# A change to a kernel

A Trainium2 kernel in raw Bass. Each change is traced through the code before it is run; then its result is given, and at the end why.

## The inputs

From the reference program:

~~~python
D_MODEL = 1024
BATCH = 1
SEQ = 512
DEPTH = 2
CHUNK = 64
N_MIXERS = 2
HEAD_SIZE = 64
N_HEADS = D_MODEL // HEAD_SIZE
D_FF = 4 * D_MODEL
CONV_WIDTH = 3
D_DECAY_LORA = 64
D_AAA_LORA = 64
D_MV_LORA = 32
D_GATE_LORA = 160
N_CONV_LAYERS = (DEPTH + 1) // 2
N_RWKV_LAYERS = DEPTH // 2
N_VRES = max(N_RWKV_LAYERS - 1, 0)
N_MOD = 6
NORM_EPS = 1e-6
GN_EPS = 64e-5
DEPTH_2 = 1
N_MEM = 256
RET_HEADS = 4
RET_DV = D_MODEL // 2 // RET_HEADS
RET_DK = RET_DV // 2
RET_QK_W = RET_HEADS * RET_DK
RET_V_W = RET_HEADS * RET_DV
DIFF_HEADS = 4
DIFF_DH = D_MODEL // 2 // DIFF_HEADS // 2
DIFF_DV = 2 * DIFF_DH
DIFF_QK_W = DIFF_HEADS * 2 * DIFF_DH
DIFF_V_W = DIFF_HEADS * DIFF_DV
MIX_W = RET_V_W + DIFF_V_W
IN_COLS = 2 * RET_QK_W + 2 * RET_V_W + 2 * DIFF_QK_W + DIFF_V_W
XATTN_HEADS = 4
XATTN_DH = D_MODEL // XATTN_HEADS
D_FF_2 = ((8 * D_MODEL // 3 + 127) // 128) * 128
RET_CHUNK = 128
Q_BLOCK = 128
ROPE_BASE = 10000.0
EPS = 1e-6
_drawn_inputs = setup_inputs
def setup_inputs(seed=0):
    out = dict(first_inputs(seed))
    for name, value in second_inputs(seed + 1).items():
        if name != "x":
            out[name + "_2"] = value
    return out
def setup_inputs(seed=0):
    import zlib
    import numpy as np
    out = dict(_drawn_inputs(seed))
    spreads = {}
    factors = {'rw_w1': 8.0,
     'rw_w2': 8.0,
     'rw_a0': 6.881,
     'rw_a1': 6.792,
     'rw_a2': 6.791,
     'rw_k_k': 2.892,
     'rw_ln_w': 6.559,
     'rw_ln_b': 8.0,
     'ffn1_norm_2': 6.202,
     'mix_norm_2': 3.218,
     'ret_out_norm_2': 8.0,
     'diff_lq1_2': 4.721,
     'diff_lk1_2': 8.0,
     'diff_out_norm_2': 25.355,
     'xattn_norm_2': 8.0,
     'mem_norm_2': 8.0,
     'ffn2_norm_2': 21.338,
     'final_norm_2': 8.016}
    for name, (base, spread) in spreads.items():
        noise = np.random.default_rng([zlib.crc32(name.encode()), seed]).standard_normal(out[name].shape)
        drawn = base * np.exp(spread * noise) if base else spread * noise
        out[name] = __import__('jax').numpy.asarray(drawn.astype(out[name].dtype))
    for name, factor in factors.items():
        out[name] = (out[name] * factor).astype(out[name].dtype)
    return out
~~~

## The kernel

This version passes the check below. Parts that the changes do not touch are left out, as marked.

~~~python
from contextlib import ExitStack
import math
from concourse import mybir
F32 = mybir.dt.float32
F32R = mybir.dt.float32r
U32 = mybir.dt.uint32
ALU = mybir.AluOpType
ACT = mybir.ActivationFunctionType
AX = mybir.AxisListType.X
MUL, ADD, SUB, MAXO = ALU.mult, ALU.add, ALU.subtract, ALU.max
VECS = ["g00", "g01", "g10", "g11", "final_g", "cw0", "cw1", "cw2",
        "mu0", "mu1", "mu2", "mu3", "mu4", "mu5", "w0", "a0", "k_k", "k_a", "r_k", "ln_w", "ln_b",
        "ffn1_norm", "mix_norm", "xattn_norm", "mem_norm", "ffn2_norm", "final_norm",
        "ret_norm", "diff_norm"]
VOFF = {n: 8 * i for i, n in enumerate(VECS)}
NRAW = 4
NSPLIT = 3
# ... lines 18 to 30 left out
DEPTH_K = {n: kc for n, _, _, kc in PROJ}
# ... lines 32 to 40 left out
WANT = pieces()
FIRST = {}
LAST = {}
for _u, _p in enumerate(WANT):
    FIRST.setdefault(_p[0], _u)
    LAST[_p[0]] = _u
HALT = FIRST["gw2"]
WHOLE = [u for n in ("da1", "ga1", "da2", "gb1") for u in range(FIRST[n], LAST[n] + 1)]
SPLIT = [u for u in range(len(WANT)) if u not in WHOLE]
SLOT = {u: (i - SPLIT.index(HALT)) % NSPLIT for i, u in enumerate(SPLIT)}
EARLIER = {u: SPLIT[i - NSPLIT] for i, u in enumerate(SPLIT) if i >= NSPLIT and not HALT <= u < HALT + NSPLIT}
POOLED = range(FIRST["w_in"] + 8, LAST["w_in"] + 1)
def steps(name):
    for u in range(FIRST[name], LAST[name] + 1):
        _, kind, a, k0, n = WANT[u]
        if kind == "m":
            mms = [(a, k0 + i, i) for i in range(n)]
            ended = [a] if k0 + n == DEPTH_K[name] else []
        else:
# ... lines 60 to 65 stand in the diff
        self.value = {}
        self.counted = False
        self.count = dict.fromkeys(sems, 0)
    def again(self):
        self.counted = True
        self.count = dict.fromkeys(self.sems, 0)
    def up(self, sem, *events, by=1):
        self.count[sem] += by
        for e in events:
            self.value[e] = (self.sems[sem], self.count[sem])
        return self.sems[sem], by
    def at(self, *event):
        return self.value[event] if self.counted else (None, 0)
class Waits:
# ... lines 80 to 82 left out
    def wait_ge(self, sem, value):
        if self.eng is not None and self.passed.get(sem.name, 0) < value:
            self.passed[sem.name] = value
            self.eng.wait_ge(sem, value)
class Counted:
    def then_inc(self, sem, by):
        return self
# ... lines 90 to 94 left out
class Banks:
# ... lines 96 to 100 left out
        self.before = {}
        self.held = set()
    def take(self, key, hold=False):
# ... lines 104 to 109 left out
        earlier, self.before[b], self.place[key] = self.before.get(b), key, b
        return b, earlier
    def take_two(self, key, hold=False):
# ... lines 113 to 116 left out
        earlier = [self.before[i] for i in (b, b + 1) if i in self.before]
        self.before[b] = self.before[b + 1] = key
        self.place[key] = b
# ... lines 120 to 122 left out
    def release(self, key, n=1):
        for i in range(n):
            self.held.discard(self.place[key] + i)
# ... lines 126 to 131 left out
def key_order():
    at = [[] for _ in range(25)]
    for f in range(8):
        at[f].append(("mix", 40 + f))
    for f, i in enumerate([1, 2, 4, 5, 7, 8, 9, 10]):
# ... lines 137 to 188 left out
SUMS = {"ret": HEADS[0:4], "diff": HEADS[4:7], "last": HEADS[7:8]}
SUMS_OF = {x: b for b, xs in SUMS.items() for x in xs}
FIRST_COL = {"ret": 0, "diff": 16, "last": 28}
# ... lines 192 to 194 left out
    at = [[] for _ in range(30)]
# ... lines 196 to 223 left out
    at[18] = [("out", 0), ("out", 1)] + at[18] + [("out", 2)] + [("spread", "diff", hh) for hh in range(3)]
# ... lines 225 to 238 left out
    at = [[] for _ in range(20)]
# ... lines 240 to 258 left out
def build(nc, D, out):
    ctx = ExitStack()
    with ctx:
# ... lines 262 to 269 left out
        S = Signals({n: ctx.enter_context(nc.semaphore("s_" + n)) for n in names})
        B = Banks()
        ps = ctx.enter_context(nc.psum_tensor("ps", [128, 8, 512], F32))
        X = sb("X", [128, 8, 512])
# ... lines 274 to 278 left out
        ones = sb("ones", [128, 128])
# ... lines 280 to 295 left out
        RG = SQ + 8192
        WK = RG + 40960
# ... lines 298 to 300 left out
        sqt = [sqa[:, 0], sqa[:, 1]]
        acc, rstd = sqa[:, 2], sqa[:, 3]
        raw_ = at_("raw", RG, [128, NRAW, 1024])
        WHs = at_("WHs", RG + 16384, [128, NSPLIT, 1024], F32R)
        WLs = at_("WLs", RG + 16384 + 4096 * NSPLIT, [128, NSPLIT, 1024], F32R)
        HH = at_("HH", WK, [128, 8, 512], F32R)
        HL = at_("HL", WK + 16384, [128, 8, 512], F32R)
# ... lines 308 to 317 left out
        ML = [at_("M%df" % i, WK + 32800 + 32768 * i, [128, 8, 512]) for i in range(2)]
        MW = {n: at_("M" + n, WK + o, [128, 8, 512]) for n, o in (("d", 49184), ("a", 65568), ("g", 81952))}
# ... lines 320 to 363 left out
        XF = X[:, :, :].rearrange("p f t -> p (f t)")
# ... lines 365 to 370 left out
        mA, mR, m1 = [over(msk[:, 64 * i:64 * i + 64], 4) for i in (0, 1, 3)]
# ... lines 372 to 395 left out
        h = lambda k: (HH[:, k], HL[:, k])
# ... lines 397 to 409 left out
        def taken(*key):
            return ps[:, B.place[key]]
        def taken_two(*key):
            return ps[:, B.place[key]:B.place[key] + 2]
        def odd(x, n):
            return x.rearrange("p (n two b) -> p n two b", two=2, b=n)[:, :, 1]
        def pe_program(pe, on):
            def bank(*key, hold=False):
                b, earlier = B.take(key, hold)
                if earlier is not None:
                    on.wait_ge(*S.at("free", *earlier))
                return ps[:, b]
            def bank_two(*key, hold=False):
                b, earlier = B.take_two(key, hold)
                for x in earlier:
                    on.wait_ge(*S.at("free", *x))
                return ps[:, b:b + 2]
# ... lines 427 to 435 stand in the diff
                on.wait_ge(*S.at("rec", tag))
                for c in range(col, col + 4):
                    w = r4[:, c:c + 1].to_broadcast([128, 128])
                    t = pe.matmul(o[:, 128 * (c - col):128 * (c - col) + 128], w, ident[:, :], start=True, stop=True)
                t.then_inc(*S.up("mm_norm", ("full", "rb", tag)))
# ... lines 441 to 459 stand in the diff
                        if events:
# ... lines 461 to 466 stand in the diff
                        after(u - FIRST[name])
            def turn(o, x, events, sem, cols=4):
                for j in range(cols):
                    t = pe.transpose(o[:, 128 * j:128 * j + 128], x(j), ident[:, :])
                t.then_inc(*S.up(sem, *events))
            on.wait_ge(*S.at("tables"))
            norm("a")
            dense("cw_in", h, lambda k: ("HL", "a", k))
            dense("cw_out", hm, lambda k: ("zlo", k))
            for layer in (0,):
                norm("m0")
                dense("mw1_0a", h, lambda k: ("HL", "m0", k))
                dense("mw2_0a", hm, lambda k: ("mlo", "mw1_0a", k))
                dense("mw1_0b", h, lambda k: ("HL", "m0", k))
                dense("mw2_0b", hm, lambda k: ("mlo", "mw1_0b", k))
# ... lines 482 to 485 left out
            def gates(name):
                w, o = raw(FIRST[name]), bank(name, 0)
                for k in range(8):
                    on.wait_ge(*S.at("xlo", 24 + k))
                    t = pe.matmul(o, w[:, 128 * k:128 * k + 128], MW["g"][:, k], start=k == 0, stop=k == 7)
                t.then_inc(*S.up("mm_dense", ("full", name, 0), ("used", FIRST[name])))
            dense("wv", xm(0), lambda k: ("xlo", k))
            w, o = raw(FIRST["da1"]), bank("da1", 0)
            for k in range(8):
                for p, x in enumerate("da"):
                    on.wait_ge(*S.at("xlo", 8 + 8 * p + k))
                    t = pe.matmul(o[half(p)], w[:, 128 * k + 64 * p:128 * k + 64 * p + 64], MW[x][:, k], start=k == 0, stop=k == 7)
            t.then_inc(*S.up("mm_dense", ("full", "da1", 0), ("used", FIRST["da1"])))
            gates("ga1")
            w = raw(FIRST["da2"])
            on.wait_ge(*S.at("inner", 0))
            on.wait_ge(*S.at("inner", 1))
            for m in range(8):
                for p, name in enumerate(("dw2", "aw2")):
                    o = bank(name, m)
                    t = pe.matmul(o, w[half(p), 128 * m:128 * m + 128], T64[half(p)], start=True, stop=True)
                    t.then_inc(*S.up("mm_dense", ("full", name, m), ("used", FIRST["da2"])))
            gates("gb1")
            def keys(i):
                for what, f in KEYS[i]:
                    if what == "sums":
                        o = bank("sums", f)
# ... lines 513 to 518 left out
                    if what == "spread":
                        o = bank("unit", f)
# ... lines 521 to 527 left out
            dense("wk", xm(0), lambda k: ("xlo", 32 + k), after=keys)
            dense("wr", xm(1), lambda k: ("xlo", 40 + k), after=lambda i: keys(i + 12))
            def ready(c, f):
                on.wait_ge(*S.at("l", f))
                on.wait_ge(*S.at("a2", f))
                on.wait_ge(*S.at("K2", f))
                on.wait_ge(*S.at("R", f))
# ... lines 535 to 698 left out
            def gate_out(m):
# ... lines 700 to 703 left out
                for k in range(2):
                    on.wait_ge(*S.at("lo", u + k))
# ... lines 706 to 710 left out
                t.then_inc(*S.up("mm_dense", ("full", "gw2", m), ("used", u), ("used", u + 1)))
            for x in SCAN:
# ... lines 713 to 725 left out
                if x[0] == "bonus" and x[2] == 1:
# ... lines 727 to 729 left out
                    pe.matmul(o, bones[:, :], sqt[f % 2], start=True, stop=True).then_inc(*S.up("mm_scan", ("full", "bonus", f)))
# ... lines 731 to 749 left out
            def norms_within(i):
                if i == 0:
# ... lines 752 to 756 left out
                    t.then_inc(*S.up("mm_norm", ("full", "norm", "fg2")))
# ... lines 758 to 764 left out
            def attend(what, *x):
# ... lines 766 to 821 left out
                if what == "sum":
# ... lines 823 to 827 left out
                    for c in range(4):
                        col = 4 * SUMS[batch].index(x) + c
# ... lines 830 to 833 left out
                if what == "spread":
                    batch = SUMS_OF[x]
                    col = FIRST_COL[batch] + 4 * SUMS[batch].index(x)
# ... lines 837 to 842 left out
                if what == "msum":
                    o = bank("norm", "mem")
                    on.wait_ge(*S.at("acc", "mem", 7))
                    for c in range(2):
                        t = pe.matmul(o[:, c:c + 1], acc[:, 128 * c:128 * c + 128], ones[:, 0:1], start=True, stop=True)
                    t.then_inc(*S.up("mm_norm", ("full", "norm", "mem")))
                if what == "mspread":
                    o = bank("rb", "mem", hold=True)
                    on.wait_ge(*S.at("rec", "mem"))
# ... lines 852 to 854 left out
                    t.then_inc(*S.up("mm_norm", ("full", "rb", "mem")))
                if what == "mend":
                    B.release(("rb", "mem"))
            def attend_in(first):
                def mid(i, place, places):
                    if i >= first and i - first + (18 if first == 0 else 0) < len(ATTENTION):
                        row = ATTENTION[i - first + (18 if first == 0 else 0)]
                        for j, x in enumerate(row):
                            if (j + 1) * places // (len(row) + 1) == place:
                                attend(*x)
# ... lines 865 to 872 left out
            def recall(what, n):
# ... lines 874 to 885 left out
                if what == "turn":
                    o = bank("xt", n)
                    on.wait_ge(*S.at("xshared", n))
                    turn(o, lambda j: EBx[:, n % 4, 128 * j:128 * j + 128], [("full", "xt", n)], "mm_attn", 2)
                if what == "read":
                    for e in range(2):
                        o = bank("xo", n, e)
# ... lines 893 to 900 left out
            def recall_in(first):
                def mid(i, place, places):
                    row = MEMORY[first + i]
                    for j, x in enumerate(row):
                        if (j + 1) * places // (len(row) + 1) == place:
                            recall(*x)
                return mid
            dense("wkv", lambda k: (MNs[:, 0, k], MNs[:, 1, k]), lambda k: ("mnlo", k), n=256, after=norm_beside)
            dense("wq", h, lambda k: ("HL", "xa", k), mid=recall_in(0))
            dense("wo", lambda k: (OX[0][:, k], OX[1][:, k]), lambda k: ("oxlo", k), mid=recall_in(8))
            ffn(2, "f2")
            norm("end")
        def act_program(act, on):
            weights = [0]
            warmed = [0]
            def ahead(u, limit):
                while weights[0] < min(u + AHEAD + 1, limit):
                    v = weights[0]
                    weights[0] += 1
                    if v in WHOLE:
                        continue
                    n = 128 * WANT[v][4]
                    on.wait_ge(*S.at("raw", v))
                    if v in EARLIER:
                        on.wait_ge(*S.at("used", EARLIER[v]))
# ... lines 926 to 932 left out
                    act.activation(WHs[:, SLOT[v], 0:n], raw_[:, v % NRAW, 0:n], ACT.Copy).then_inc(*S.up("w_hi", ("hi", v)))
# ... lines 934 to 938 left out
                    on.wait_ge(*S.at("warm", i - 1))
                act.activation(st[:, 7:8], eps6[:, 0:1], func).then_inc(*S.up("a_warm", ("warm", i)))
            def dense(name, evac=None, after=None):
                limit = HALT if FIRST[name] < HALT else len(WANT)
                for u, _, ended in steps(name):
                    ahead(u, limit)
                    if after:
                        after(u - FIRST[name])
                    for m in ended:
                        if evac:
                            evac(m)
            def root(tag):
                on.wait_ge(*S.at("full", "norm", tag))
                on.wait_ge(*S.at("eps"))
                act.activation(r4[:, 0:4], taken("norm", tag)[:, 0:4], ACT.Sqrt, scale=1.0 / 1024,
# ... lines 954 to 960 stand in the diff
            def norm_within(tag):
                def after(i):
                    if i == 0:
                        root(tag)
                    if i == 2:
                        spread(tag)
                return after
            def square(tag, f, src, n=512):
                if f >= 2:
                    on.wait_ge(*S.at("acc", tag, f - 2))
                act.activation(sqt[f % 2][:, 0:n], src, ACT.Square).then_inc(*S.up("a_norm", ("sq", tag, f)))
            def residual(name):
                def evac(m):
# ... lines 974 to 978 left out
                    on.wait_ge(*S.at("X", to, m))
                    square(tag, m, X[:, m])
                    if name in GAINS:
                        act.activation(HH[:, m], X[:, m], ACT.Identity,
                                       scale=gains(name)[:, m:m + 1]).then_inc(*S.up("a_in", ("HH", tag, m)))
                    if name == "mw2_1b":
                        if m:
                            on.wait_ge(*S.at("acc2", m - 1))
                        act.activation(r1, X[:, m], ACT.Square, scale=vc("final_g", m)).then_inc(*S.up("a_norm", ("sq2", m)))
                return evac
            def shifted(tag, layer, j, f):
                on.wait_ge(*S.at("t", tag, f))
                act.activation(HH[:, f], sqt[f % 2], ACT.Identity, bias=md(layer, j, f)).then_inc(*S.up("a_in", ("HH", tag, f)))
            on.wait_ge(*S.at("cb"))
            act.activation(sqt[0], cbc[:, 0:512], ACT.Sigmoid).then_inc(*S.up("a_norm", ("csig", 0)))
            act.activation(sqt[1], cbc[:, 512:1024], ACT.Sigmoid).then_inc(*S.up("a_norm", ("csig", 1)))
            on.wait_ge(*S.at("X", "x0", 7))
            for f in range(8):
                if f < 2:
                    on.wait_ge(*S.at("cs", f))
                square("a", f, X[:, f])
# ... lines 1000 to 1004 left out
            def conv(n):
                j, what = n // 3, n % 3
                if what == 0:
# ... lines 1008 to 1010 left out
                    act.activation(cg[j % 2], taken("cw_in", n), ACT.Copy).then_inc(*S.up("a_evac", ("cg", j), ("free", "cw_in", n)))
                if what == 2:
                    on.wait_ge(*S.at("zb", j))
                    act.activation(HM[:, 0, j], cv[j % 4], ACT.Copy).then_inc(*S.up("a_evac", ("zhi", j)))
            dense("cw_in", conv, lambda i: shifted("a", 0, 0, i + 2) if i < 6 else None)
            dense("cw_out", residual("cw_out"))
            def hidden(name):
                def evac(m):
                    on.wait_ge(*S.at("full", name, m))
                    if m >= 4:
                        on.wait_ge(*S.at("mlo", name, m - 4))
                    act.activation(tmp_[:, m % 4], taken(name, m), ACT.Relu).then_inc(*S.up("a_evac", ("relu", name, m), ("free", name, m)))
                    on.wait_ge(*S.at("relu", name, m))
                    act.activation(HM[:, 0, m], tmp_[:, m % 4], ACT.Square).then_inc(*S.up("a_evac", ("mhi", name, m)))
# ... lines 1025 to 1037 left out
            def mix_first(t):
# ... lines 1039 to 1041 left out
                if t // 8 == 4:
                    on.wait_ge(*S.at("used", LAST["wv"]))
                dst = ML[i][:, f] if t // 8 in (0, 4) else MW[i][:, f]
                act.activation(dst, H[:, f, 1:513], ACT.Identity,
                               scale=omu[:, 8 * mu + f:8 * mu + f + 1]).then_inc(*S.up("a_mix", ("mixa", t)))
            def mix_high(t):
                i, f = MIXES[t // 8][1], t % 8
                on.wait_ge(*S.at("mixb", t))
                act.activation(MX[i][0][:, f], ML[i][:, f], ACT.Copy).then_inc(*S.up("a_mix", ("xhi", t)))
# ... lines 1051 to 1066 left out
            def copied(name, key, dst):
                def evac(m):
                    if m % 2:
                        on.wait_ge(*S.at("full", name, m))
                        act.activation(dst[:, m], taken(name, m), ACT.Copy).then_inc(*S.up("a_evac", (key, m), ("free", name, m)))
                return evac
            def value(m):
                on.wait_ge(*S.at("full", "wv", m))
                act.activation(V[:, m], taken("wv", m), ACT.Copy).then_inc(*S.up("a_evac", ("V", m), ("free", "wv", m)))
# ... lines 1076 to 1095 left out
            for m in range(8):
                on.wait_ge(*S.at("full", "dw2", m))
                on.wait_ge(*S.at("kept"))
                act.activation(X[:, m], taken("dw2", m), ACT.Sigmoid, bias=vc("w0", m)).then_inc(*S.up("a_evac", ("sg", m), ("free", "dw2", m)))
# ... lines 1100 to 1102 left out
            def keys(i):
                for what, f in KEYS[i]:
                    if what == "mix":
                        mix_high(f)
                    if what == "ex":
                        on.wait_ge(*S.at("used", LAST["gb1"]))
                        on.wait_ge(*S.at("lc2", f))
                        act.activation(K[:, f], X[:, f], ACT.Exp, scale=-SC).then_inc(*S.up("a_mix", ("ex", f)))
# ... lines 1111 to 1123 left out
                    if what == "lead":
                        on.wait_ge(*S.at("used", LAST["wk"]))
                        on.wait_ge(*S.at("fc", f))
                        on.wait_ge(*S.at("ex", f))
                        act.activation(c64(L[:, f])[:, :, 1:64], c64(X[:, f])[:, :, 0:63], ACT.Exp, scale=SC).then_inc(*S.up("a_mix", ("l1", f)))
                        act.activation(L[:, f, 0:512:64], lmid[:, f, :], ACT.Exp, scale=-SC).then_inc(*S.up("a_mix", ("l0", f)))
                        on.wait_ge(*S.at("l1", f))
                        act.activation(X[:, f], X[:, f], ACT.Exp, scale=SC).then_inc(*S.up("a_mix", ("e", f)))
# ... lines 1132 to 1139 left out
            def moved(dst, src, *key, event):
                on.wait_ge(*S.at("full", *key))
                act.activation(dst, src, ACT.Copy).then_inc(*S.up("a_scan", event, ("free", *key)))
            def group(c, hf, part):
                g = 2 * c + hf
                if part == "w":
                    for u in range(2):
                        dst = Wkb[c % 3][half(u)].rearrange("p (q n) -> p q n", q=2)[:, :, 256 * hf:256 * hf + 256]
# ... lines 1148 to 1158 left out
            def through(c, u, part):
# ... lines 1160 to 1164 left out
                if part == "ls" and cc:
                    on.wait_ge(*S.at("full", "ys", cc))
                    for p in range(2):
                        act.activation(YT[half(p), :, 64 * cc:64 * cc + 64], by64(taken("ys", cc, p)[half(p)]),
                                       ACT.Copy).then_inc(*S.up("a_scan", ("ys", cc), ("free", "ys", cc, p)))
# ... lines 1170 to 1181 left out
            for x in SCAN:
                if x[0] == "norm":
                    group_norm(*x[1:])
                if x == ("gate_in",):
                    on.wait_ge(*S.at("Y", 2, 1))
                    for j in range(2):
                        on.wait_ge(*S.at("gk", j))
                        act.activation(GHs[:, 0, j], GH[:, j], ACT.Copy).then_inc(*S.up("a_scan", ("ghhi", j)))
# ... lines 1190 to 1205 left out
            for m in range(8):
# ... lines 1207 to 1209 left out
                act.activation(MX[0][0][:, m], YT[:, m], ACT.Copy).then_inc(*S.up("a_in", ("oghi", m)))
            dense("w_o", residual("w_o"))
            mlp(1)
            def norms_within(i):
                if i == 0:
                    root("fg")
                    on.wait_ge(*S.at("ms2"))
                    act.activation(r4[:, 4:8], r4[:, 4:8], ACT.Sqrt, scale=1.0 / 1024, bias=one).then_inc(*S.up("a_norm", ("root2",)))
# ... lines 1218 to 1222 left out
            def ffn(n, tag):
                waiting = []
                def finish():
                    j = waiting.pop(0)
                    on.wait_ge(*S.at("h3", n, j))
                    act.activation(HID[:, 0, j], pr[2 * (j % 4) + 1], ACT.Copy).then_inc(*S.up("a_in", ("hhi", n, j)))
                def evac(m):
# ... lines 1230 to 1235 left out
                    act.activation(sqt[j % 2], pr[2 * (j % 4)], ACT.Sigmoid).then_inc(*S.up("a_evac", ("sg", n, j)))
# ... lines 1237 to 1243 left out
            def attend(what, *x):
                if what == "vt":
                    k = x[0]
                    dst, c = (rvT, k - 4) if k < 8 else (dvT, k - 20)
                    on.wait_ge(*S.at("full", "turned", k))
                    act.activation(dst[:, :, 128 * c:128 * c + 128], q4(taken("turned", k)),
                                   ACT.Copy).then_inc(*S.up("a_attn", ("vt", k), ("free", "turned", k)))
# ... lines 1251 to 1253 left out
                if what == "store":
# ... lines 1255 to 1258 left out
                    act.activation(sqt[i % 2], taken("o", *x), ACT.Square).then_inc(*S.up("a_attn", ("squared", *x)))
                    if x[0] == "ret":
                        on.wait_ge(*S.at("full", "rs", 7 if x[1] < 2 else 15))
                    act.activation(so(*x), taken("o", *x), ACT.Copy).then_inc(*S.up("a_attn", ("stored", *x), ("free", "o", *x)))
# ... lines 1263 to 1285 left out
                if what == "turn":
# ... lines 1287 to 1293 left out
                    act.activation(atb[:, hh % 2, 0:i + 1, 128 * i:128 * i + 128],
                                   taken("dt", n)[:, 0:128 * (i + 1)].rearrange("p (j q) -> p j q", q=128),
                                   ACT.Copy).then_inc(*S.up("a_attn", ("atb", n), ("free", "dt", n)))
                if what == "root":
                    batch = x[0]
                    col, n = FIRST_COL[batch], 4 * len(SUMS[batch])
# ... lines 1300 to 1307 left out
                if what == "out":
# ... lines 1309 to 1311 left out
                    on.wait_ge(*S.at("used", LAST["w_in"]))
                    act.activation(HH[:, j], so(kind, hh), ACT.Copy,
                                   scale=1.0 if kind == "ret" else 1.0 - LAMBDA_INIT).then_inc(*S.up("a_attn", ("ohi", j)))
                if what == "msq":
                    f = x[0]
                    on.wait_ge(*S.at("mem"))
# ... lines 1318 to 1320 left out
                if what == "msum":
                    on.wait_ge(*S.at("full", "norm", "mem"))
                    act.activation(r4[:, 0:2], taken("norm", "mem")[:, 0:2], ACT.Sqrt, scale=1.0 / 1024,
                                   bias=one).then_inc(*S.up("a_norm", ("root", "mem"), ("free", "norm", "mem")))
                if what == "ml":
                    f = x[0]
                    on.wait_ge(*S.at("t", "mem", f))
                    on.wait_ge(*S.at("full", "o", "diff", 3))
                    act.activation(MNs[:, 0, f], MEM[:, f], ACT.Copy).then_inc(*S.up("a_in", ("mnhi", f)))
# ... lines 1330 to 1340 left out
            def norm_beside(i):
# ... lines 1342 to 1345 left out
                if 4 <= i < 12:
                    f = i - 4
                    on.wait_ge(*S.at("t", "xa", f))
                    act.activation(HH[:, f], sqt[f % 2], ACT.Copy).then_inc(*S.up("a_in", ("HH", "xa", f)))
            def key_value(m):
                if m % 2:
                    on.wait_ge(*S.at("full", "wkv", m))
                    o = KTm[:, m] if m < 8 else VFm[:, m - 8]
                    act.activation(o, taken("wkv", m)[:, 0:256], ACT.Copy).then_inc(*S.up("a_evac", ("kv", m), ("free", "wkv", m)))
            def recall(what, n):
                if what == "mv":
                    on.wait_ge(*S.at("full", "mv", n))
                    act.activation(MV[:, :, 128 * n:128 * n + 128], q2(taken("mv", n)[:, 0:256]),
                                   ACT.Copy).then_inc(*S.up("a_attn", ("MV", n), ("free", "mv", n)))
# ... lines 1360 to 1366 left out
                if what == "turn":
# ... lines 1368 to 1371 left out
                    act.activation(PTx[:, hh % 2, :, 128 * i:128 * i + 128], q2(taken("xt", n)[:, 0:256]),
                                   ACT.Copy).then_inc(*S.up("a_attn", ("ptx", n), ("free", "xt", n)))
                if what == "read":
                    for e in range(2):
                        on.wait_ge(*S.at("full", "xo", n, e))
                        act.activation(OX[0][:, 2 * n + e], taken("xo", n, e), ACT.Copy).then_inc(*S.up("a_attn", ("oxhi", 2 * n + e)))
# ... lines 1378 to 1387 left out
        def dve_program(dve, on):
            weights = [0]
            ada_next = [16]
            def ahead(u, limit):
                while weights[0] < min(u + AHEAD + 1, limit):
                    v = weights[0]
                    weights[0] += 1
                    if v in POOLED or v in WHOLE:
                        continue
                    s, n = SLOT[v], 128 * WANT[v][4]
                    on.wait_ge(*S.at("hi", v))
                    dve.tensor_tensor(WLs[:, s, 0:n], raw_[:, v % NRAW, 0:n], WHs[:, s, 0:n].bitcast(F32),
                                      SUB).then_inc(*S.up("w_lo", ("lo", v)))
            def dense(name, evac=None, after=None):
                limit = HALT if FIRST[name] < HALT else len(WANT)
                for u, _, ended in steps(name):
                    ahead(u, limit)
                    if after:
                        after(u - FIRST[name])
                    for m in ended:
# ... lines 1408 to 1416 left out
                if u >= 96:
                    return
                ada_next[0] += 1
                dot(u, ada[:, u % NADA])
                if u % 8 == 7:
                    dve.tensor_tensor(mod[:, u - 7:u + 1], mod[:, u - 7:u + 1], adab[:, u - 7:u + 1],
                                      ADD).then_inc(*S.up("v_mod", ("mod", u // 8)))
            def inverse(tag):
                on.wait_ge(*S.at("root", tag))
                dve.reciprocal(r4[:, 0:4], r4[:, 0:4]).then_inc(*S.up("v_norm", ("rec", tag)))
            def norm_within(tag):
                def after(i):
                    if i == 0:
# ... lines 1430 to 1435 stand in the diff
                else:
                    on.wait_ge(*S.at("acc", tag, f - 1))
                    dve.tensor_tensor(acc[:, 0:n], acc[:, 0:n], sqt[f % 2][:, 0:n], ADD).then_inc(*S.up("v_norm", ("acc", tag, f)))
            def residual(name):
                def evac(m):
                    of, to, tag = RESIDUAL[name]
                    on.wait_ge(*S.at("full", name, m))
                    if of in ("x0", "back"):
                        on.wait_ge(*S.at("X", of, 7))
                    else:
                        on.wait_ge(*S.at("X", of, m))
                    if isinstance(GATE[name], tuple):
                        on.wait_ge(*S.at("mod", 6 * GATE[name][0] + GATE[name][1]))
                    dve.scalar_tensor_tensor(out=X[:, m], in0=taken(name, m), scalar=gate(name, m), in1=X[:, m], op0=MUL,
                                             op1=ADD).then_inc(*S.up("v_evac", ("X", to, m), ("free", name, m)))
                    if tag:
                        add_square(tag, m)
                    if name in GAINS:
                        on.wait_ge(*S.at("HH", tag, m))
                        dve.scalar_tensor_tensor(out=HL[:, m], in0=X[:, m], scalar=gains(name)[:, m:m + 1], in1=HH[:, m].bitcast(F32),
                                                 op0=MUL, op1=SUB).then_inc(*S.up("v_in", ("HL", tag, m)))
                    if name == "mw2_1b":
                        on.wait_ge(*S.at("sq2", m))
                        if m == 0:
                            dve.tensor_copy(acc2, r1).then_inc(*S.up("v_norm", ("acc2", m)))
                        else:
                            on.wait_ge(*S.at("acc2", m - 1))
# ... lines 1463 to 1471 stand in the diff
                scaled(tag, f, sqt[f % 2], coef[:, f:f + 1])
            def shifted(tag, layer, j, f):
                on.wait_ge(*S.at("HH", tag, f))
                dve.scalar_tensor_tensor(out=HL[:, f], in0=sqt[f % 2], scalar=md(layer, j, f), in1=HH[:, f].bitcast(F32), op0=ADD,
                                         op1=SUB).then_inc(*S.up("v_in", ("HL", tag, f)))
            def coefficients(tag, layer, j, gname):
                on.wait_ge(*S.at("mod", 6 * layer + j))
                on.wait_ge(*S.at("mod", 6 * layer + j + 1))
                dve.scalar_tensor_tensor(out=coef[:, 0:8], in0=mod[:, layer * 48 + (j + 1) * 8:layer * 48 + (j + 2) * 8], scalar=1.0,
                                         in1=vc(gname, 0, 8), op0=ADD, op1=MUL).then_inc(*S.up("v_mod", ("coef", tag)))
                on.wait_ge(*S.at("coef", tag))
            dve.memset(ones[:, :], 1.0).then_inc(*S.up("v_const", ("ones",)))
            dve.memset(eps6[:, 0:1], 1e-6).then_inc(*S.up("v_const"))
            dve.memset(eps6[:, 1:2], 64e-5).then_inc(*S.up("v_const", ("eps",)))
            for i in range(2):
                on.wait_ge(*S.at("csig", i))
                dve.tensor_tensor(cbc[:, 512 * i:512 * i + 512], cbc[:, 512 * i:512 * i + 512], sqt[i],
# ... lines 1489 to 1492 left out
            def first(f):
                on.wait_ge(*S.at("vec"))
                for u in (8 + f, f):
                    dot(u, ada1[:, u])
                    dve.tensor_tensor(mod[:, u:u + 1], mod[:, u:u + 1], adab[:, u:u + 1], ADD).then_inc(*S.up("v_mod", ("col", u)))
                on.wait_ge(*S.at("col", 8 + f))
# ... lines 1499 to 1506 left out
            def conv(n):
# ... lines 1508 to 1513 left out
                if what == 1:
# ... lines 1515 to 1521 left out
                    if j >= 4:
                        on.wait_ge(*S.at("zlo", j - 4))
# ... lines 1524 to 1530 left out
                if what == 2:
# ... lines 1532 to 1534 left out
                    on.wait_ge(*S.at("zhi", j))
                    dve.tensor_tensor(HM[:, 1, j], cv[c], HM[:, 0, j].bitcast(F32), SUB).then_inc(*S.up("v_in", ("zlo", j)))
            dense("cw_in", conv, lambda i: first(i + 2) if i < 6 else ada_step())
            dense("cw_out", residual("cw_out"), ada_step)
            def hidden(name):
                def evac(m):
                    x = tmp_[:, m % 4]
                    on.wait_ge(*S.at("mhi", name, m))
                    dve.tensor_tensor(x, x, x, MUL).then_inc(*S.up("v_evac", ("t2", name, m)))
                    on.wait_ge(*S.at("t2", name, m))
                    dve.tensor_tensor(HM[:, 1, m], x, HM[:, 0, m].bitcast(F32), SUB).then_inc(*S.up("v_in", ("mlo", name, m)))
# ... lines 1546 to 1570 left out
            def mix_sum(t):
# ... lines 1572 to 1576 left out
                dve.scalar_tensor_tensor(out=x, in0=H[:, f, 0:512], scalar=vc("mu%d" % mu, f), in1=x, op0=MUL,
                                         op1=ADD).then_inc(*S.up("v_mix", ("mixb" if split else "xlo", t)))
            def mix_low(t):
                i, f = MIXES[t // 8][1], t % 8
                on.wait_ge(*S.at("xhi", t))
                dve.tensor_tensor(MX[i][1][:, f], ML[i][:, f], MX[i][0][:, f].bitcast(F32),
                                  SUB).then_inc(*S.up("v_mix", ("xlo", t)))
# ... lines 1584 to 1599 left out
            def copied(name, key, dst):
                def evac(m):
                    if m % 2 == 0:
                        on.wait_ge(*S.at("full", name, m))
                        dve.tensor_copy(dst[:, m], taken(name, m)).then_inc(*S.up("v_evac", (key, m), ("free", name, m)))
# ... lines 1605 to 1619 left out
            on.wait_ge(*S.at("used", LAST["da1"]))
# ... lines 1621 to 1627 left out
            on.wait_ge(*S.at("used", LAST["da2"]))
# ... lines 1629 to 1631 left out
            def keys(i):
                for what, f in KEYS[i]:
# ... lines 1634 to 1646 left out
                    if what == "factor":
                        on.wait_ge(*S.at("lc2", f))
                        dve.tensor_copy(fct[:, f, :], X[:, f, 63:512:64]).then_inc(*S.up("v_mix", ("fc", f)))
# ... lines 1650 to 1671 left out
            def receptance(m):
                on.wait_ge(*S.at("full", "wr", m))
                on.wait_ge(*S.at("e", m))
                dve.tensor_tensor(R[:, m], taken("wr", m), X[:, m], MUL).then_inc(*S.up("v_mix", ("R", m), ("free", "wr", m)))
# ... lines 1676 to 1679 left out
            def group(c, hf, part):
                g = 2 * c + hf
                T, Pm, XT = units(Tb[c % 3], hf), Pb[c % 2], XTb[c % 2]
                if part in ("pa", "pk"):
# ... lines 1684 to 1686 left out
                    if part == "pa":
                        on.wait_ge(*S.at("R", 7))
                        dve.tensor_tensor(fj(T), near, m1, MUL).then_inc(*S.up("v_scan", ("T0", c, hf)))
# ... lines 1690 to 1715 left out
            def through(c, u, part):
                cc = 2 * c + u
                Wk = Wkb[c % 3]
                if part == "ls" and cc:
                    for hf in range(2):
                        on.wait_ge(*S.at("w", c, hf, u))
                    for p in range(2):
                        on.wait_ge(*S.at("full", "ls", cc, p))
                        dst = Wk[half(u), 512 * p:512 * p + 512]
                        dve.tensor_tensor(dst, dst, taken("ls", cc, p)[half(u)], ADD).then_inc(*S.up("v_scan", ("wk", cc, p), ("free", "ls", cc, p)))
# ... lines 1726 to 1789 left out
            for m in range(8):
# ... lines 1791 to 1795 left out
                if m % 2 == 0:
                    on.wait_ge(*S.at("oghi", m))
                    dve.tensor_tensor(MX[0][1][:, m], YT[:, m], MX[0][0][:, m].bitcast(F32), SUB).then_inc(*S.up("v_in", ("oglo", m)))
            dense("w_o", residual("w_o"))
            on.wait_ge(*S.at("vec"))
            dve.tensor_tensor(fg1, vc("final_g", 0, 8), vc("ffn1_norm", 0, 8), MUL).then_inc(*S.up("v_norm", ("fg1",)))
            on.wait_ge(*S.at("fg1"))
            mlp(1)
            def norms_within(i):
                ra, rb = r4[:, 0:4], r4[:, 4:8]
# ... lines 1806 to 1808 left out
                    dve.tensor_tensor(rb, ra, ra, MUL).then_inc(*S.up("v_norm", ("rr",)))
# ... lines 1810 to 1815 left out
                    dve.tensor_tensor(rb, rb, ra, MUL).then_inc(*S.up("v_norm", ("rec", "fg2")))
# ... lines 1817 to 1853 left out
            def attend(what, *x):
# ... lines 1855 to 1910 left out
                if what == "root":
                    batch = x[0]
                    col, n = FIRST_COL[batch], 4 * len(SUMS[batch])
# ... lines 1914 to 2055 left out
        def sp_program(sp, on):
            def weights(first, last):
                for v in range(first, last):
# ... lines 2059 to 2061 left out
                    src = D[name][a, k] if kind != "m" else D[name][a, :, 128 * k:128 * (k + n)]
# ... lines 2063 to 2108 left out
def kernel(**inp):
# ... lines 2110 to 2207 left out
    for n, v in d.items():
        v = np.ascontiguousarray(v)
        arrays["in_" + n] = v
        D[n] = nc.dram_tensor("in_" + n, v.shape, mb.dt.from_np(v.dtype), kind="ExternalInput").ap()
    D["x_keep"] = nc.dram_tensor("x_keep", (128, 8, 512), mb.dt.float32, kind="Internal").ap()
# ... lines 2213 to 2217 left out
~~~

## The check

Each version is built for the chip and then run in the instruction-level simulator with its race detector on. The run must end, and the outputs must be finite and agree with the reference within bounds. A version can fail by a data race, a semaphore race, a deadlock, NaN or inf, wrong values, a read of memory that it has not written, or a refusal by the build. The simulator fills memory that was never written with NaN and refuses most reads of bytes that still belong to an earlier tile.

## Change 1, to the kernel above

~~~diff
--- before.py
+++ after.py
@@ -60,6 +60,7 @@
             mms = [(a * n + i, k0, i) for i in range(n)]
             ended = [m for m, _, _ in mms] if k0 == DEPTH_K[name] - 1 else []
         yield u, mms, ended
+HIGH = {"HL": "HH", "zlo": "zhi", "mlo": "mhi", "xlo": "xhi", "oglo": "oghi", "hlo": "hhi", "olo": "ohi", "mnlo": "mnhi", "oxlo": "oxhi"}
 class Signals:
     def __init__(self, sems):
         self.sems = sems
@@ -427,9 +428,12 @@
             def total(tag, src=acc):
                 o = bank("norm", tag)
                 on.wait_ge(*S.at("ones"))
-                on.wait_ge(*S.at("acc", tag, 7))
+                on.wait_ge(*S.at("acc", tag, 6))
                 for c in range(4):
-                    t = pe.matmul(o[:, c:c + 1], src[:, 128 * c:128 * c + 128], ones[:, 0:1], start=True, stop=True)
+                    pe.matmul(o[:, c:c + 1], src[:, 128 * c:128 * c + 128], ones[:, 0:1], start=c == 0, stop=False)
+                on.wait_ge(*S.at("sq", tag, 7))
+                for c in range(4):
+                    t = pe.matmul(o[:, c:c + 1], sqt[1][:, 128 * c:128 * c + 128], ones[:, 0:1], start=False, stop=c == 3)
                 t.then_inc(*S.up("mm_norm", ("full", "norm", tag)))
             def spread(tag, col=0):
                 o = bank("rb", tag)
@@ -441,19 +445,26 @@
             def norm(tag):
                 total(tag)
                 spread(tag)
+            def high(key):
+                return (HIGH[key[0]], *key[1:])
             def dense(name, x, ready, n=512, after=None, mid=None):
                 o = {}
                 for u, mms, ended in steps(name):
                     s = SLOT[u]
-                    on.wait_ge(*S.at("lo", u))
+                    apart = WANT[u][1] == "k" and not ended
+                    on.wait_ge(*S.at("hi", u))
                     for i, (m, k, c) in enumerate(mms):
                         if k == 0:
                             o[m] = bank(name, m, hold=True)[:, 0:n]
-                        on.wait_ge(*S.at(*ready(k)))
                         hi, lo = x(k)
                         w = slice(128 * c, 128 * c + 128)
+                        on.wait_ge(*S.at(*high(ready(k))))
                         pe.matmul(o[m], WHs[:, s, w], hi, start=k == 0, stop=False)
+                        if apart:
+                            continue
+                        on.wait_ge(*S.at(*ready(k)))
                         pe.matmul(o[m], WHs[:, s, w], lo, start=False, stop=False)
+                        on.wait_ge(*S.at("lo", u))
                         t = pe.matmul(o[m], WLs[:, s, w], hi, start=False, stop=k == DEPTH_K[name] - 1)
                         events = [("full", name, m)] if m in ended and k == DEPTH_K[name] - 1 else []
                         events += [("used", u)] if i == len(mms) - 1 else []
@@ -461,6 +472,17 @@
                             t.then_inc(*S.up("mm_dense", *events))
                         if mid:
                             mid(u - FIRST[name], i, len(mms))
+                    if apart:
+                        on.wait_ge(*S.at("lo", u))
+                        for m, k, c in mms:
+                            pe.matmul(o[m], WLs[:, s, 128 * c:128 * c + 128], x(k)[0], start=False, stop=False)
+                        for i, (m, k, c) in enumerate(mms):
+                            on.wait_ge(*S.at(*ready(k)))
+                            t = pe.matmul(o[m], WHs[:, s, 128 * c:128 * c + 128], x(k)[1], start=False, stop=False)
+                            if i == len(mms) - 1:
+                                t.then_inc(*S.up("mm_dense", ("used", u)))
+                            if mid:
+                                mid(u - FIRST[name], i, len(mms))
                     for m in ended:
                         B.release((name, m))
                     if after:
@@ -954,7 +976,8 @@
                                bias=one).then_inc(*S.up("a_norm", ("root", tag), ("free", "norm", tag)))
             def spread(tag, o=rstd):
                 on.wait_ge(*S.at("full", "rb", tag))
-                act.activation(o, taken("rb", tag), ACT.Copy).then_inc(*S.up("a_norm", ("rstd", tag), ("free", "rb", tag)))
+                free = [] if tag in ("a", "m0", "r", "m1") else [("free", "rb", tag)]
+                act.activation(o, taken("rb", tag), ACT.Copy).then_inc(*S.up("a_norm", ("rstd", tag), *free))
             def norm(tag):
                 root(tag)
                 spread(tag)
@@ -1430,6 +1453,8 @@
                         inverse(tag)
                 return after
             def add_square(tag, f, n=512):
+                if f == 7 and tag != "mem":
+                    return
                 on.wait_ge(*S.at("sq", tag, f))
                 if f == 0:
                     dve.tensor_copy(acc[:, 0:n], sqt[0][:, 0:n]).then_inc(*S.up("v_norm", ("acc", tag, f)))
@@ -1463,9 +1488,11 @@
                             dve.tensor_tensor(acc2, acc2, r1, ADD).then_inc(*S.up("v_norm", ("acc2", m)))
                 return evac
             def scaled(tag, f, dst, scalar):
-                on.wait_ge(*S.at("rstd", tag))
-                dve.scalar_tensor_tensor(out=dst, in0=X[:, f], scalar=scalar, in1=rstd, op0=MUL,
-                                         op1=MUL).then_inc(*S.up("v_norm", ("t", tag, f)))
+                at_once = tag in ("a", "m0", "r", "m1") and f == 0
+                on.wait_ge(*(S.at("full", "rb", tag) if at_once else S.at("rstd", tag)))
+                free = [("free", "rb", tag)] if tag in ("a", "m0", "r", "m1") and f == 1 else []
+                dve.scalar_tensor_tensor(out=dst, in0=X[:, f], scalar=scalar, in1=taken("rb", tag) if at_once else rstd, op0=MUL,
+                                         op1=MUL).then_inc(*S.up("v_norm", ("t", tag, f), *free))
             def shifted_by_norm(tag, f):
                 if f >= 2:
                     on.wait_ge(*S.at("HL", tag, f - 2))
~~~

### Trace

1. Hunks in order.
- `HIGH`: a name map from low-half events to high-half events.
- `total`: waits `acc 6`, does four matmuls of `src` into columns 0..3 of bank `("norm", tag)`, waits `sq 7`, then adds four matmuls of `sqt[1]`.
- PE `dense`: waits `hi` for u first and `lo` later. Pieces of kind "k" that end nothing ("apart") run hi·hi, then WL·hi, then WH·lo, with `used` and `mid` in the last loop.
- ACT `spread`: no `free rb` for tags a, m0, r, m1.
- `add_square`: returns at f = 7 unless the tag is mem.
- `scaled`: for these four tags, f = 0 waits `full rb` and reads bank `rb` from PSUM. f = 1 signals `free rb`.

2. Do the PSUM flags in `total` add correctly? c = 0 has `start=True`, which clears the written bits of the bank in all four quadrants and writes column 0. c = 1, 2, 3 have `start=False`, find their bits clear and overwrite. After `sq 7`, columns 0..3 all have set bits, so the four `sqt[1]` products add. The Trainium skill, under "PSUM — Partial Sum Buffer", gives this as a legal idiom: `first_mm` only on the first matmul in the bank, with disjoint columns. The only later stop flag is at c = 3, and on the chip `last_mm` has no effect. The sum is acc(0..6) + square 7. `acc` is `sqa[:, 2]` and `sqt[1]` is `sqa[:, 1]`, the same tensor and dtype, so the operand is legal.

3. Who writes `sqt[1]` before and after PE reads it? `square(tag, 7, ...)` writes `sqt[7 % 2]` after `acc 5`, the last DVE read of square 5. PE waits `("sq", tag, 7)`. The next printed writer in a norm is `scaled` at f = 1, which waits `rstd`. `rstd` follows `full rb`, and `spread` on PE waits `rec`. `rec` waits `root`, and `root` waits `full norm`, which the last matmul on `sqt[1]` signals. In ffn, ACT writes `sqt[j % 2]` behind `root` on its own queue when the norm runs in the first piece. PE matmuls complete in program order, so the last increment covers all eight.

4. Does anything still ask for `acc tag 7`? `square` asks at most f - 2 = 5. `msum` asks `("acc", "mem", 7)`, and mem is exempt from the early return. No other printed line asks for it. PE's read of `acc` waits `acc 6`, which is still signalled.

5. Do all `HIGH` names exist?
- HL→HH: residual and `shifted` signal `("HH", tag, f)`, and `norm_beside` does so for xa.
- zlo→`("zhi", j)`, mlo→`("mhi", name, m)`, oglo→`("oghi", m)`, hlo→`("hhi", n, j)`, olo→`("ohi", j)`, mnlo→`("mnhi", f)` and oxlo→`("oxhi", 2n+e)` are each printed on ACT with the same indices.
- xlo is used by `dense` with k, 32 + k and 40 + k. `mix_high(t)` gives `("xhi", t)` there. The unsplit 8..31 are read by `gates` and the da1 loop, which still wait `xlo`.

Each of these events is carried by the instruction that writes the high half, so the earlier read finds finished bytes.

6. Weights. `("hi", v)` is on the ACT write of `WHs[:, SLOT[v]]`. `lo` for u is awaited before any `WLs` read in both branches. The slot is rewritten after `("used", EARLIER[v])`. In the apart branch the `used` increment sits on the last WH·lo matmul, after every other read of the slot. A normal piece keeps `used` on its last WL matmul. This closes.

7. Values in the apart branch. At k = 0, output m gets WH·hi with `start=True`, then WL·hi and WH·lo with start False, each in its own bank. At a middle k all are False. The last k is not apart, since `ended` is then non-empty, and it supplies stop and `full`. The same three products are summed. `mid` is called once per i, and never in the first loop because of `continue`.

8. Could taking all n banks before the first `mid` block PE? Previously each output's bank was taken with mids between; now n banks are held first. The widths of the "k" pieces and the search in `take` are left out. Later pieces of a group already ran mids with all n held, so room for them existed. No cycle is visible in the printed lines.

9. When is `rb` freed? `scaled` at f = 1 waits `rstd`, so ACT's copy has finished. DVE is strict FIFO, so f = 0's read precedes. A later PE user of the bank waits `free`, carried by `t 1`. At f = 1, `shifted_by_norm` does not wait for `HL`, so t 1 needs no PE work beyond the norm and there is no cycle.

10. Operands of the f = 0 op: `in0=X[:, 0]` is SBUF, `in1` is one fp32 PSUM bank of 512 columns, and the output is SBUF. That is one PSUM tensor input, which VectorE allows.

11. What orders the two readers of `rb`? ACT does `on.wait_ge(*S.at("full", "rb", tag))` and then copies all 512 columns × 128 partitions of `taken("rb", tag)` to `rstd`. DVE at f = 0 does `on.wait_ge(*(S.at("full", "rb", tag) if at_once ...))` and reads the same 512 columns. Both wait for the same increment of `mm_norm` and start together once it lands. Before the change DVE waited for `rstd`, carried by ACT's copy; that wait is gone for f = 0.

12. Can another wait restore that order? For tag a, `first(0)` waits `vec` and `col`, neither of which follows ACT's copy. `coefficients` waits `mod` and `coef`, produced on DVE. ACT's `shifted` waits `t`, but on ACT that comes after the copy and does not delay it. No printed line makes either reader wait for the other.

13. Does read against read matter? The same PSUM page states that two engines on one bank × quadrant collide, ScalarE read with VectorE read included, raising `PSUM_COLLISION` and mostly returning wrong data. The passing code's printed shared reads are kept apart, as here by `rstd`. The page does not say whether the simulator's detector reports two reads, so doubt remains. The pattern first occurs in norm a, at the start.

14. Weighing: the reordered products, the flags, the event names and the frees hold in the printed lines. The remaining fault is the unordered ACT and DVE access to bank `rb` for tags a, m0, r and m1. The forecast is a PSUM bank conflict reported as a data race. A pass would follow if the detector ignores read pairs.

Verdict before the run: it fails with a data race (chance of passing: 40 in 100).

### Result

The version failed with a data race.

~~~text
PsumBankConflict: PSUM bank conflict (core 0): DVE READ(ps) and the earlier Activation READ(ps) both use PSUM bank 1, partitions 0-31, and nothing orders them: the earlier instruction is Activation instruction #13 and engine DVE is only synchronized with Activation instructions through #12.
Prior Instruction I-15079 : ACT Activation wait:S[s_mm_norm]>=2 out=[dt.float32@sqa_49_set+1536:[[2048, 128], [1, 512]]] in=[dt.float32@ps_set+512:[[4096, 128], [1, 512]], 0, 1, 0] func=ActivationFunctionType.Copy  update:S[s_a_norm]++1
Current Instruction I-18064 : DVE TensorScalarPtr wait:S[s_mm_norm]>=2 out=[dt.float32@sqa_49_set:[[2048, 128], [1, 512]]] in=[dt.float32@X_set:[[4096, 128], [1, 512]], dt.float32@coef_set:[[8, 128], [1, 1]], dt.float32@ps_set+512:[[4096, 128], [1, 512]]] op0=AluOpType.mult reverse0=False op1=AluOpType.mult reverse1=False apply_transpose=False is_tensor_scalar_addr=False is_scalar_tensor_tensor=True is_tensor_tensor_scan=False negate_second_output=False  update:S[s_v_norm]++1
~~~

## Trying a fix

Steps 11 to 13 found this. PSUM bank 1 is `rb` of tag a: Activation instruction #13 is `spread`'s copy, and the DVE read is `scaled` at f = 0. Both wait `s_mm_norm` >= 2. The copy must follow `t 0`; waiting for `rstd` would undo the early read.

~~~diff
--- before.py
+++ after.py
@@ -978,4 +978,6 @@
                 on.wait_ge(*S.at("full", "rb", tag))
                 free = [] if tag in ("a", "m0", "r", "m1") else [("free", "rb", tag)]
+                if not free:
+                    on.wait_ge(*S.at("t", tag, 0))
                 act.activation(o, taken("rb", tag), ACT.Copy).then_inc(*S.up("a_norm", ("rstd", tag), *free))
             def norm(tag):
~~~

For all four tags ACT now copies `rb` after DVE's direct read, and `t 1` still waits for that copy before it frees the bank. `t 0` needs only `full rb` and earlier coefficients, so no cycle shows. The risks are left-out ACT work that DVE needs before `t 0`, and a later fault in the reordered products or the skipped `acc 7`, hidden by this early stop. A pass is more likely than not. Chance of passing: 70 in 100.

The patched version passed the check.

The patched version passed, so the two reads of `rb`, which both remain, are now ordered, and no other fault shows in this check; it was not run on a chip. The patch cures the fault, because the ACT copy now follows the DVE read. It gives up the overlap of the two, and `rstd` now waits for `t 0`. The forecast's list of what `t 0` needs rests partly on left-out lines. The printed lines show no other such pair.

## Why change 1 failed

The rule is on the Trainium skill's PSUM page: two engines may not use one bank and quadrant at the same time, reads against reads included. Before the change `scaled` did not read bank `rb` at all: it waited for `rstd` and read ACT's copy in SBUF.

The fault matters on a chip too, whenever the two reads overlap: the page measured ScalarE-read with VectorE-read raising `PSUM_COLLISION`, with mostly wrong data.

The trace in hindsight. The forecast was right, and by the right cause. Steps 11 and 12 decided it and hold. The doubt in step 13, whether the detector reports two reads, is settled: it does. Step 13 is wrong to count `rb` among the passing code's shared reads, since there `scaled` read only the SBUF copy. Step 8 rested on the left-out search in `take`, and parts of steps 4 and 5 on printed lines only. The patched version keeps the split accumulation, the shortened `acc` chain, the reordered products and the direct read at f = 0, and passes the check with them. The trace named no second fault.

To carry over. When a change lets a second engine read a PSUM result directly instead of its SBUF copy, check that something orders the two readers, because ScalarE and VectorE reads of one bank and quadrant at the same time conflict even though neither writes.
